# A change to a kernel

A Trainium2 kernel in Tile. Each change is traced through the code before it is run; then its result is given, and at the end why.

## The inputs

From the reference program:

~~~python
D_MODEL = 1024
BATCH = 1
SEQ = 256
DEPTH = 1
CHUNK = 64
Q_BLOCK = 2 * CHUNK
HEAD_DIM = 64
CONV_CH = 256
CONV_W = 3
SB_HEADS = 6
FOX_HEADS = 6
SB_DIM = SB_HEADS * HEAD_DIM
FOX_DIM = FOX_HEADS * HEAD_DIM
D_MIX = CONV_CH + SB_DIM + FOX_DIM
D_IN = 3 * CONV_CH + 3 * SB_DIM + 3 * FOX_DIM + FOX_HEADS
N_MOD = 6
N_EXPERTS = 32
TOP_K = 4
D_EXPERT = D_MODEL
SWIGLU_ALPHA = 1.702
SWIGLU_LIMIT = 7.0
EPS = 1e-6
DEPTH_2 = 2
CTX_LEN = 256
GRID_W = 64
NA_HEADS = 6
NA_WIN_ROWS = 8
NA_WIN_COLS = 16
GLA_HEADS = 4
GLA_DK = 32
GLA_DV = 64
GLA_RANK = 16
GLA_GATE_NORM = 16.0
GLA_CHUNK = 64
GQA_Q_HEADS = 6
GQA_KV_HEADS = 2
GQA_REP = GQA_Q_HEADS // GQA_KV_HEADS
Q_BLOCK_2 = 128
ROPE_THETA = 10000.0
ROPE_AXIS_PAIRS = HEAD_DIM // 4
FFN_HIDDEN = ((8 * D_MODEL + 3 * 256 - 1) // (3 * 256)) * 256
NA_W = NA_HEADS * HEAD_DIM
GLA_KW = GLA_HEADS * GLA_DK
GLA_VW = GLA_HEADS * GLA_DV
GQA_QW = GQA_Q_HEADS * HEAD_DIM
GQA_KVW = GQA_KV_HEADS * HEAD_DIM
LN_EPS = 1e-5
def setup_inputs(seed=0):
    out = dict(first_inputs(seed))
    for name, value in second_inputs(seed + 1).items():
        if name != "x":
            out[name + "_2"] = value
    return out
def setup_inputs(seed=0):
    import zlib
    import numpy as np
    out = dict(_drawn_inputs(seed))
    spreads = {}
    factors = {'sb_q_g': 5.863,
     'sb_k_g': 6.691,
     'fox_q_g': 6.221,
     'fox_k_g': 4.97,
     'router_b': 3.468,
     'b_mlp1': 8.0,
     'b_mlp2': 8.0,
     'ctx_2': 4.228,
     'b_ada_2': 5.556,
     'na_rpb_2': 64.0,
     'gla_wa2_2': 6.472,
     'gla_ba_2': 45.082,
     'gla_norm_w_2': 8.0,
     'gqa_qnorm_w_2': 8.0,
     'gqa_knorm_w_2': 8.0}
    for name, (base, spread) in spreads.items():
        noise = np.random.default_rng([zlib.crc32(name.encode()), seed]).standard_normal(out[name].shape)
        drawn = base * np.exp(spread * noise) if base else spread * noise
        out[name] = jnp.asarray(drawn.astype(out[name].dtype))
    for name, factor in factors.items():
        out[name] = (out[name] * factor).astype(out[name].dtype)
    return out
~~~

## The kernel

This version passes the check below. Parts that the changes do not touch are left out, as marked.

~~~python
import math
from itertools import chain
from contextlib import ExitStack
import numpy as np
import concourse.bass as bass
import concourse.tile as tile
from concourse import mybir
from concourse.masks import make_identity
from concourse._compat import with_exitstack
F32 = mybir.dt.float32
F32R = mybir.dt.float32r
I32 = mybir.dt.int32
# ... lines 13 to 16 left out
AX = mybir.AxisListType
PSUM = bass.MemoryType.PSUM
P = 128
T = 256
D = 1024
KC = 8
NE = 32
EPS = 1e-6
NEG = -1e30
RAWS = 5
SHARE = 2.0
# ... lines 28 to 34 stand in the diff
LN_EPS = 1e-5
ALPHA = 4.0 ** 0.25
GLA_SCALE = 32 ** -0.5
GLA_GATE_NORM = 16.0
class Weights:
    def __init__(self, nc, pool, name, width, raws, halves=0, ahead=2, pool_every=1 << 30, queue=None):
        self.nc, self.pool, self.name, self.width = nc, pool, name, width
        self.raws, self.halves, self.ahead, self.pool_every = raws, halves, ahead, pool_every
        self.queue = queue or nc.sync
        self.order, self.parts = [], {}
        self.used = self.loaded = self.cut = 0
    def plan(self, srcs, split=True, pieces=1):
        for src in srcs:
# ... lines 48 to 50 left out
            m = src.shape[-1] // pieces
            for h in range(pieces):
                self.order.append((src[:, h * m:(h + 1) * m], split))
    def take(self, held=0):
        nc, i = self.nc, self.used
        self.used += 1
        while self.loaded < min(len(self.order), i - held + self.raws):
            src, _ = self.order[self.loaded]
            if callable(src):
                src = src()
            n = src.shape[-1]
            t = self.pool.tile([P, self.width], F32, name=f"{self.name}_raw", bufs=self.raws)
            self.queue.dma_start(t[:, :n], src)
            self.parts[self.loaded] = t[:, :n]
            self.loaded += 1
        while self.cut < min(self.loaded, i + self.ahead):
            r = self.parts[self.cut]
            if self.order[self.cut][1]:
# ... lines 69 to 71 left out
                hi = self.pool.tile([P, self.width], F32R, name=f"{self.name}_hi", bufs=self.halves)[:, :n]
                lo = self.pool.tile([P, self.width], F32R, name=f"{self.name}_lo", bufs=self.halves)[:, :n]
# ... lines 74 to 80 left out
        keep = self.order, self.parts, self.used, self.loaded, self.cut
        self.order, self.parts, self.used, self.loaded, self.cut = [], {}, 0, 0, 0
# ... lines 83 to 86 left out
class Build:
    def __init__(self, ctx, tc, io):
# ... lines 89 to 92 left out
        self.const = ctx.enter_context(tc.tile_pool(name="const", bufs=1))
        self.constants()
    def constants(self):
        nc, p = self.nc, self.const
        nc.scalar.preload_act_table_set("natural_log_exp_and_others")
        ident = p.tile([P, P], F32, name="ident")
        make_identity(nc, ident)
        self.ident = ident
        ones = p.tile([P, P], F32, name="ones")
        nc.gpsimd.memset(ones, 1.0)
        self.ones = ones
# ... lines 104 to 109 left out
        nc.gpsimd.affine_select(tri_gt, ones, [[-1, P]], ALU.is_gt, 0.0, base=0, channel_multiplier=1)
        tri_le = p.tile([P, P], F32, name="tri_le")
        nc.gpsimd.affine_select(tri_le, ones, [[1, P]], ALU.is_ge, 0.0, base=0, channel_multiplier=-1)
        tri_lt = p.tile([P, P], F32, name="tri_lt")
        nc.gpsimd.affine_select(tri_lt, ones, [[1, P]], ALU.is_gt, 0.0, base=0, channel_multiplier=-1)
        self.tri_gt, self.tri_le, self.tri_lt = tri_gt, tri_le, tri_lt
        causal = p.tile([P, P], F32, name="causal")
        iota = p.tile([P, NE], F32, name="iota32")
        nc.gpsimd.iota(iota, [[1, NE]], base=0, channel_multiplier=0, allow_small_or_imprecise_dtypes=True)
        bsel = p.tile([P, NE], F32, name="bsel")
        nc.vector.tensor_reduce(bsel, ident.rearrange("p (j v) -> p v j", j=4), AX.X, ALU.add)
        tmp = causal[:, 0:NE]
        number = p.tile([P, 1], F32, name="number32")
        nc.vector.tensor_tensor(tmp, bsel, iota, op=ALU.mult)
        nc.vector.tensor_reduce(number, tmp, AX.X, ALU.add)
        self.iota, self.bsel, self.number = iota, bsel, number
# ... lines 126 to 135 left out
    def all(steps):
        for _ in steps:
            pass
    def split(self, hi, lo, src):
        self.nc.scalar.activation(hi, src, AF.Copy)
        self.nc.vector.tensor_tensor(lo, src, hi.bitcast(F32), op=ALU.subtract)
    def mm3(self, out, lhs, rhs, start, stop):
        nc = self.nc
        (lh, ll), (rh, rl) = lhs, rhs
# ... lines 145 to 152 stand in the diff
        nc.scalar.activation(out, out, AF.Exp, scale=-0.5)
    def sigmoid(self, out, x):
        nc = self.nc
        nc.scalar.activation(out, x, AF.Exp, scale=-1.0)
        nc.vector.tensor_scalar(out, out, 1e38, None, op0=ALU.min)
        nc.scalar.activation(out, out, AF.Ln, bias=1.0)
        nc.scalar.activation(out, out, AF.Exp, scale=-1.0)
    def silu_cols(self, c, n, tmp, pool, name):
        nc = self.nc
        e = tmp.tile([P, KC, n], F32, name=f"{name}_e")
        nc.scalar.activation(e, c, AF.Exp, scale=-1.0)
# ... lines 164 to 169 left out
    def ada(self, w, sc, nv, out, bias, pool, slabs, ones=()):
        nc = self.nc
        n = len(slabs)
        ps = self.bank()
        for i in range(n):
            k = 0
            while k < KC:
                part = w.take()
                for c in range(0, part.shape[-1], 512):
                    j = k % 4
                    nc.tensor.matmul(ps[32 * j:32 * j + 32], sc[:, k, 12 - nv * i:44 - nv * i], part[:, c:c + 512],
# ... lines 181 to 187 left out
        pt = self.bank()
# ... lines 189 to 196 left out
        for s in slabs:
            if s // 2 in ones:
                nc.gpsimd.tensor_scalar(out[:, :, s * 4:s * 4 + 4], out[:, :, s * 4:s * 4 + 4], 1.0, None, op0=ALU.add)
    def ada_by_hand(self, w, sc, out, bias, pool, s, one=False):
# ... lines 201 to 203 left out
        while k < KC:
            part = w.take()
            for c in range(0, part.shape[-1], 512):
                v = sc[:, k, 12:13]
                if k == 0:
                    nc.vector.tensor_scalar(acc, part[:, c:c + 512], v, None, op0=ALU.mult)
                else:
                    nc.vector.scalar_tensor_tensor(acc, part[:, c:c + 512], v, acc, op0=ALU.mult, op1=ALU.add)
                k += 1
        yield
        ps = self.bank()
        for j in range(4):
            nc.tensor.transpose(ps[:, j * P:(j + 1) * P], acc[:, j * P:(j + 1) * P], self.ident)
        z = out[:, 0, s * 4:s * 4 + 4]
        nc.vector.tensor_reduce(z, ps.rearrange("p (j q) -> p j q", j=4), AX.X, ALU.add)
        nc.vector.tensor_tensor(z, z, bias[:, s * 4:s * 4 + 4], op=ALU.add)
# ... lines 220 to 222 left out
    def headnorm(self, src, out, gains, p2, ps1, tag="ps"):
        nc = self.nc
        for j in range(0, len(src), 2):
            m = min(2, len(src) - j)
            sq = p2.tile([P, 2, T], F32, name="sq", bufs=1)
            for i in range(m):
                nc.scalar.activation(sq[:, i], src[j + i], AF.Square)
            pq = ps1.tile([P, 512], F32, name=tag)
            nc.tensor.matmul(pq[:, 0:m * T], self.blk, sq[:, 0:m], start=True, stop=True)
            nc.scalar.activation(sq[:, 0:m], pq[:, 0:m * T], AF.Ln, bias=self.eps, scale=1.0 / 64)
# ... lines 233 to 244 stand in the diff
            f.plan([io["w_ada_2"][l, s] for l, n in ((0, range(8, 12)), (1, range(4))) for s in n], False, 2)
            vec = p.tile([P, 105], F32, name="vec")
            nc.sync.dma_start(vec, io["vec1"])
            c, n1g, bada, qkg, ong, n2g, cw = (vec[:, 0:8], vec[:, 8:16], vec[:, 16:64], vec[:, 64:68],
                                               vec[:, 68:76], vec[:, 76:84], vec[:, 84:90])
            x = keep["x1"]
            nc.sync.dma_start(x, io["x"])
            rowb = p.tile([P, 38], F32, name="rowb")
            wflog = p.tile([P, KC, 6], F32, name="wflog")
            wr = p.tile([P, KC, NE], F32, name="wr")
            def load_rest():
                nc.sync.dma_start(rowb, io["rowb1"])
                nc.sync.dma_start(wflog, io["w_flog"])
                nc.sync.dma_start(wr, io["router_w"])
# ... lines 259 to 266 stand in the diff
            for k in range(KC):
                nc.scalar.activation(xn[:, k], x[:, k], AF.Square)
                nc.tensor.matmul(d, self.ones, xn[:, k], start=k == 0, stop=k == KC - 1)
            self.rstd(rs, d, D, self.eps)
            for k in range(0, KC, 2):
# ... lines 272 to 279 stand in the diff
                    next(one)
                    next(two)
                    if last:
                        self.all(last)
                    last = one
                    yield 11.8
# ... lines 286 to 304 stand in the diff
                    nc.vector.scalar_tensor_tensor(x[:, k], self.part(acc, k), mod[:, 0, 16 + k:17 + k], x[:, k], op0=ALU.mult, op1=ALU.add)
                    sq.append(p2.tile([P, T], F32, name="sq", bufs=3))
                    nc.scalar.activation(sq[k], x[:, k], AF.Square)
                    if k > 1:
# ... lines 309 to 341 stand in the diff
                        for i in range(4):
# ... lines 343 to 349 stand in the diff
        a1 = p.tile([P, 8], F32, name="a1v")
        nc.vector.scalar_tensor_tensor(a1, mod[:, 0, 8:16], 1.0, n1g, op0=ALU.add, op1=ALU.mult)
        zf = p.tile([P, 2, 6], F32, name="zf")
        pz = [ps.tile([P, 512], F32, name="ps")[:, 0:6] for _ in range(2)]
        def gates(full, k):
            for t in range(2):
                nc.tensor.matmul(pz[t], full[:, t * P:(t + 1) * P], wflog[:, k], start=k == 0, stop=k == KC - 1)
        self.all(self.modulated(xn, mod[:, 0, 0:8], a1, u, p2, gates))
        for t in range(2):
            nc.vector.tensor_tensor(zf[:, t], pz[t], rowb[:, 0:6], op=ALU.add)
        yT = xn
# ... lines 361 to 425 left out
            d = ps.tile([P, 512], F32, name="ps")
# ... lines 427 to 462 left out
    def stick(self, j, qT, kT, v, yT, p2, ps):
# ... lines 464 to 471 left out
            z = ps.tile([P, 512], F32, name="ps")[:, 0:384]
# ... lines 473 to 477 left out
        nc.scalar.activation(t, t, AF.Exp, scale=-1.0)
        nc.scalar.activation(t, t, AF.Ln, bias=1.0)
# ... lines 480 to 487 left out
        for h in range(2):
            rest = ps.tile([P, 512], F32, name="ps")
# ... lines 490 to 497 left out
        o = ps.tile([P, 512], F32, name="ps")
# ... lines 499 to 505 left out
    def fox(self, j, qT, kT, v, qr, kr, yT, p2, ps):
# ... lines 507 to 510 left out
        for h in range(2):
            r = slice(h * 64, h * 64 + 64)
            hd = 2 * j + h
            s = ps.tile([P, 512], F32, name="ps")
            for qc, lo, n in ((1, 0, T), (0, T, P)):
                d = s[:, lo:lo + n]
# ... lines 517 to 519 left out
                nc.tensor.matmul(d[:, n - P:n], self.ident, self.causal, start=False, stop=True)
            nc.vector.tensor_reduce(m[:, h, 0:1], s[:, 0:T], AX.X, ALU.max, negate=True)
            nc.vector.tensor_reduce(m[:, h, 1:2], s[:, T:384], AX.X, ALU.max, negate=True)
            for i, sl in enumerate((slice(0, T), slice(T, 384))):
                nc.scalar.activation(e[:, h, sl], s[:, sl], AF.Exp, bias=m[:, h, i:i + 1], accum_out=su[:, h, i:i + 1])
# ... lines 525 to 527 left out
        for h in range(2):
            for i, sl in enumerate((slice(0, T), slice(T, 384))):
                nc.vector.tensor_scalar(e[:, h, sl], e[:, h, sl], su[:, h, i:i + 1], None, op0=ALU.mult)
        yield 0.0
        for h in range(2):
            pt = ps.tile([P, 512], F32, name="ps")
            for c in range(3):
                nc.tensor.transpose(pt[:, c * P:(c + 1) * P], e[:, h, c * P:(c + 1) * P], self.ident)
            nc.scalar.activation(eT[:, h], pt[:, 0:384], AF.Copy)
        yield 0.4
        o = ps.tile([P, 512], F32, name="ps")
        for c, (a, b, i) in enumerate(((T, 384, 0), (0, P, 0), (P, T, 1))):
            for h in range(2):
                vc = slice((2 * j + h) * 64, (2 * j + h) * 64 + 64)
                nc.tensor.matmul(o[h * 64:h * 64 + 64, 0:P] if c == 0 else o[h * 64:h * 64 + 64, P:T], v[:, i, vc], eT[:, h, a:b],
                                 start=c < 2, stop=c != 1)
        nc.vector.tensor_copy(yT[:, 5 + j], o[:, 0:T])
# ... lines 545 to 576 stand in the diff
        nc.vector.tensor_scalar(slot, slot, -1.0, None, op0=ALU.add)
        nc.vector.reciprocal(s4, s4)
        for t in range(2):
# ... lines 580 to 607 stand in the diff
        for t in range(2):
            nc.tensor.transpose(pt[0:NE, T + t * P:T + (t + 1) * P], keep["gate"][:, t], self.ident)
        slotT = p.tile([NE, T], F32, name="slotT")
        nc.vector.tensor_copy(slotT, pt[0:NE, 0:T])
        nc.scalar.activation(gateT, pt[0:NE, T:512], AF.Copy)
        pt = ps.tile([P, 512], F32, name="m")
        for i, v in enumerate((slotT, gateT)):
            for t in range(2):
                nc.tensor.matmul(pt[:, 64 * i + t * NE:64 * i + (t + 1) * NE], v[:, t * P:(t + 1) * P], perm[0:NE], start=True, stop=True)
        slot, gate = keep["rslot"], keep["rgate"]
        nc.vector.tensor_copy(slot, pt[:, 0:64].rearrange("p (t e) -> p t e", t=2))
        nc.scalar.activation(gate, pt[:, 64:P].rearrange("p (t e) -> p t e", t=2), AF.Copy)
        val = p.tile([P, 2, 16, 6], F32R, name="val")
        tok = p.tile([P, 2, 16], F32, name="tok")
        nc.gpsimd.iota(tok, [[P, 2], [0, 16]], base=1, channel_multiplier=1, allow_small_or_imprecise_dtypes=True)
        for i in (0, 5):
            nc.gpsimd.tensor_copy(val[:, :, :, i], tok)
        for i, u0, u1, r0 in ((1, 0, 16, 0), (3, 0, 8, 24), (3, 8, 16, 16)):
            g, hi = gate[:, :, r0:r0 + u1 - u0], val[:, :, u0:u1, i]
            nc.scalar.activation(hi, g, AF.Copy)
# ... lines 628 to 663 stand in the diff
            number = p.tile([P, T], F32, name="number")
            nc.gpsimd.iota(number, [[1, T]], base=0, channel_multiplier=0, allow_small_or_imprecise_dtypes=True)
            gateT = p.tile([NE, T], F32, name="gateT")
            b2 = [p2.tile([NE, 512], F32, name="b2", tag="yl") for _ in range(2)]
            for hf in range(2):
# ... lines 669 to 677 stand in the diff
            Z = ((0, 64, 0), (64, 64, 0))
            units = [(X, (u, 24 + u)) for u in range(8)] + [(Y, (8 + u, 16 + u)) for u in range(8)]
            def weights(ids):
                at = lambda src, e, *i: (lambda: src[(bass.ds(e(), 1),) + i].rearrange("a p c -> p (a c)"))
                out = [at(io["w_mlp1"], e, c, h) for c in range(4) for h in range(2) for e in ids]
                return out + [at(io["w_mlp2"], e, j) for j in range(4) for e in ids]
            def expert(r):
                reg = []
                def get():
                    if not reg:
                        reg.append(nc.values_load(keep["ids"][0:1, r:r + 1], engines=[mybir.EngineType.SP], min_val=0, max_val=NE - 1))
                    return reg[0]
                return get
            def across(xs, out):
                pt = ps.tile([P, 512], F32, name="m")
                for i in range(4):
                    nc.tensor.transpose(pt[:, i * P:(i + 1) * P], xs[:, i * P:(i + 1) * P], self.ident)
                nc.scalar.activation(out, pt, AF.Copy)
            def held(kind, slots):
                rows = p2.tile([P, 2, P], F32R, name="rows")
                for t in range(2):
                    for lo, n, e in kind:
                        nc.vector.tensor_scalar(rows[:, t, lo:lo + n], keep["place"][:, lo - first0(kind, e):lo - first0(kind, e) + n],
                                                slots(t, e), None, op0=ALU.is_equal)
                return rows
            def first0(kind, e):
                return min(lo for lo, _, d in kind if d == e)
            def inward(rows):
                xT = p2.tile([P, KC, P], F32, name="xT", bufs=1)
                for h in range(2):
                    pt = ps.tile([P, 512], F32, name="m")
                    for i in range(4):
                        c = slice((4 * h + i) * P, (4 * h + i + 1) * P)
                        for t in range(2):
                            for z in range(2):
                                nc.tensor.matmul(pt[:, i * P:(i + 1) * P], keep["h2"][z][:, t, c], rows[:, t], start=t + z == 0, stop=t + z == 2)
# ... lines 714 to 755 left out
                    nc.vector.scalar_tensor_tensor(x[:, k + i], d[:, i * T:(i + 1) * T], keep["gate2"][:, k + i:k + i + 1], x[:, k + i],
                                                   op0=ALU.mult, op1=ALU.add)
# ... lines 758 to 783 left out
            def unit(kind, n, xT, bl, behind=None, ahead=None):
                aT = p2.tile([P, KC, P], F32, name="aT", bufs=1)
                waiting = None
                for b in range(2):
                    u = []
                    for v in range(2):
# ... lines 790 to 792 left out
                        if waiting is not None and v == 0:
# ... lines 794 to 841 left out
            most = nc.values_load(keep["most"][0:1, 0:1], min_val=0, max_val=T)
            with tc.tile_pool(name="past", bufs=1) as pf, tc.If(most > 0):
                ctr = pf.tile([P, 1], F32, name="ctr")
                nc.vector.memset(ctr, 0.0)
                ids = pf.tile([P, NE], F32, name="idsf")
                nc.gpsimd.iota(ids, [[1, NE]], base=0, channel_multiplier=0, allow_small_or_imprecise_dtypes=True)
                place = pf.tile([P, 2, P], F32, name="placef")
# ... lines 849 to 851 left out
                cap = pf.tile([P, NE], F32, name="capf")
# ... lines 853 to 855 left out
                    nc.vector.tensor_tensor(keep["rslot"][:, t], keep["rslot"][:, t], cap, op=ALU.subtract)
                with tc.For_i(0, NE, 1) as i:
# ... lines 858 to 862 left out
                        nc.vector.tensor_tensor(both[:, t], keep["rslot"][:, t], one, op=ALU.mult)
                        nc.vector.tensor_tensor(both[:, 2 + t], keep["rgate"][:, t], one, op=ALU.mult)
# ... lines 865 to 869 left out
                    for v in range(2):
                        with tc.If(past > v * P):
                            after = w.apart(weights([lambda: expert_id]))
                            rows = pf.tile([P, 2, P], F32, name="rowsf")
                            held_r = pf.tile([P, 2, P], F32R, name="rowsr")
                            val = pf.tile([P, 2, 2], F32, name="valf")
                            pt = ps.tile([P, 512], F32, name="m")
# ... lines 877 to 882 left out
                            lg = pf.tile([P, 2], F32, name="lgf")
# ... lines 884 to 913 left out
        for n, shape in (("vec2", [P, 16 + 96 + 6 + 64]), ("ba_rows", [P, 2, 2 * P]), ("wa2", [32, 2, 2 * P]),
                         ("rot", [P, P]), ("cs", [P, 2, T]), ("tri64", [P, 2, 2 * P])):
# ... lines 916 to 928 left out
    def ada2(self, w, l, slabs, pool):
        nv, out, bias = self.mod2_args(l)
        return self.ada(w, self.sc2, nv, out, bias, pool, slabs, (1, 4))
    def modulated(self, x, shift, scale, u, p2, also=None, normed=None):
        nc = self.nc
        uh, ul = u
        if normed:
            row, centre = normed
# ... lines 937 to 952 left out
    def weave(self, gens, fill=None, share=0.0):
# ... lines 954 to 1002 left out
    def projections(self, l, s, u, o, w, p2, ps, tag, full, done):
# ... lines 1004 to 1010 left out
        def to(out, scale=1.0):
# ... lines 1012 to 1016 left out
        def rotated(*srcs):
            for t in srcs if s == 0 else ():
                pr = ps.tile([P, 512], F32, name=tag)
                nc.tensor.matmul(pr[:, 0:T], c2["rot"], t, start=True, stop=True)
                tmp = p2.tile([P, T], F32, name="rope")
# ... lines 1022 to 1043 left out
        nc.scalar.activation(lt, lt, AF.Exp, scale=-1.0)
        nc.scalar.activation(lt, lt, AF.Ln, bias=1.0)
# ... lines 1046 to 1089 left out
    def attend(self, units, yh, yl, p2, ps, tag):
        nc = self.nc
        live, bias = {}, {}
        def ahead(n):
            if n < len(units) and units[n]["bias"] is not None:
                bias[n] = p2.tile([P, 2, T], F32, name="bias")
                nc.sync.dma_start(bias[n], units[n]["bias"])
        ahead(0)
        for n in range(len(units) + 2):
# ... lines 1099 to 1119 left out
            if 0 <= n - 1 < len(units):
# ... lines 1121 to 1126 left out
                for h in range(2):
                    pt = ps.tile([P, 512], F32, name=tag)
# ... lines 1129 to 1144 left out
    def part(acc, k):
        return acc[k // 2][:, k % 2 * T:(k % 2 + 1) * T] if isinstance(acc, list) else acc[:, k]
    def columns(self, acc, y, ks, first, last, w, ps, tag, after=None):
# ... lines 1148 to 1174 left out
        def sums(z, k, last=False):
# ... lines 1176 to 1210 left out
    def affine(self, mod, i, l, which, p):
        nc = self.nc
        shift, scale = mod[:, 24 * i:24 * i + 8], mod[:, 24 * i + 8:24 * i + 16]
# ... lines 1214 to 1219 left out
    def ffn(self, u, w, acc, p, p2, ps, tag, after=None, beside=None):
# ... lines 1221 to 1223 left out
        for j in range(FC):
# ... lines 1225 to 1238 left out
            hh = p.tile([P, T], F32R, name="hh", bufs=4)
            hl = p.tile([P, T], F32R, name="hl", bufs=4)
# ... lines 1241 to 1250 left out
    def context(self, w, ps, tag, saved):
        nc, tc, io = self.nc, self.tc, self.io
        one = lambda n: tc.tile_pool(name=n, bufs=1, side="right")
        two = lambda n: tc.tile_pool(name=n, bufs=2, side="right")
# ... lines 1255 to 1283 left out
        mod = [m[:, 1] for m in self.mod2]
# ... lines 1285 to 1319 left out
    def latent(self, w, x, saved, out, ps, tag):
        nc, tc, io = self.nc, self.tc, self.io
        one = lambda n: tc.tile_pool(name=n, bufs=1)
        two = lambda n: tc.tile_pool(name=n, bufs=2)
        with one("l1") as p, two("l2") as p2:
            def halves(*names):
                return [p.tile([P, KC, T], F32R, name=n) for n in names]
            for l in range(2):
                mod = self.mod2[l][:, 0]
# ... lines 1329 to 1345 left out
                with one("lf") as pf, two("lf2") as pf2:
                    rest = iter(())
                    if l == 0:
                        g = Weights(nc, pf, "g", 2048, 4)
                        g.plan([io["w_ada_2"][1, s] for s in range(4, 12)], False, 2)
                        _, m, bias = self.mod2_args(1)
                        rest = chain(*(self.ada_by_hand(g, self.sc2, m, bias, pf2, s, s // 2 == 4) for s in range(4, 12)))
# ... lines 1353 to 1373 left out
    def gla_states(self, o, p2, ps, tag):
# ... lines 1375 to 1387 left out
        pk = ps.tile([P, 512], F32, name=tag)
# ... lines 1389 to 1402 left out
    def gla(self, l, s, o, kv, yh, yl, p, p2, ps, tag, done):
# ... lines 1404 to 1433 left out
        for n in range(7):
# ... lines 1435 to 1440 left out
            rb, rc = bc(Bv[:, :, 0, m - 1:m]), bc(Cv[:, :, 1, 0:1])
# ... lines 1442 to 1448 left out
            mask = c2["levels"][:, n:n + 1].to_broadcast([P, 2, P])
# ... lines 1450 to 1475 left out
        nc.scalar.activation(sg, sg, AF.Exp, scale=-1.0)
        nc.scalar.activation(sg, sg, AF.Ln, bias=1.0)
# ... lines 1478 to 1483 left out
        for c in range(2):
            for j in range(2):
                for h in (2 * c, 2 * c + 1):
                    d = po[c][h % 2 * 64:h % 2 * 64 + 64, j * P:(j + 1) * P]
                    hv = slice(h * 64, h * 64 + 64)
                    nc.tensor.matmul(d, glv[:, j, hv], AT[:, 0, j, h], start=True, stop=False)
                    nc.tensor.matmul(d, glv[:, 1 - j, hv], AT[:, 1, 1 - j, h], start=False, stop=s == 1)
                    if s == 0:
                        r = slice(h * 32, h * 32 + 32)
# ... lines 1493 to 1500 left out
    def along(self, c):
        self.credit += c
        while self.credit > 0:
            d = next(self.side, None)
            if d is None:
                self.credit = -1e9
            else:
                self.credit -= d
    def last(self, x, w, saved, out):
        w.queue, w.pool_every = self.nc.sync, POOLX
        with self.tc.tile_pool(name="lps", bufs=8, space=PSUM) as ps:
            self.bank = lambda: ps.tile([P, 512], F32, name="ps")
            self.latent(w, x, saved, out, ps, "ps")
@with_exitstack
def tile_model(ctx, tc, io, out):
    b = Build(ctx, tc, io)
    nc, p = tc.nc, b.const
    x = p.tile([P, KC, T], F32, name="x1")
    saved = [{}, {}]
# ... lines 1520 to 1537 stand in the diff
def cols(v):
    v = np.asarray(v)
    return np.ascontiguousarray(v.reshape(-1, P).T)
def kmajor(w):
    n, m = w.shape
    return np.ascontiguousarray(w.reshape(n // P, P, m).transpose(1, 0, 2).reshape(P, -1))
def lay1(i):
# ... lines 1545 to 1561 left out
    wa = np.asarray(i["w_ada"])[0]
    o["w_ada"] = np.stack([kmajor(wa[:, s * 512:(s + 1) * 512]) for s in range(12)])
    wo = np.asarray(i["w_out"])[0].reshape(KC, P, D)[[*MIXED]]
    o["w_out"] = np.ascontiguousarray(wo.reshape(4, 2, P, D).transpose(0, 2, 1, 3)).reshape(4, P, 2048)
    return o
def laym(i):
# ... lines 1568 to 1570 left out
    w2 = np.asarray(i["w_mlp2"])[0].reshape(NE, 4, 2, P, D).transpose(0, 1, 3, 2, 4)
# ... lines 1572 to 1576 left out
def lay2(i):
# ... lines 1578 to 1587 left out
    wa = np.zeros((32, 2, 2, P), np.float32)
# ... lines 1589 to 1603 left out
    rows = [*range(0, 640), *(640 + h for h in ga)]
# ... lines 1605 to 1609 left out
    wa = np.asarray(i["w_ada_2"])
# ... lines 1611 to 1640 left out
def kernel(**inputs):
# ... lines 1642 to 1646 left out
    io = {n: nc.dram_tensor(f"in_{n}", a.shape, mybir.dt.from_np(a.dtype), kind="ExternalInput").ap() for n, a in arrays.items()}
# ... lines 1648 to 1652 left out
~~~

## The check

Each version is built for the chip and then run in the instruction-level simulator with its race detector on. The run must end, and the outputs must be finite and agree with the reference within bounds. A version can fail by a data race, a semaphore race, a deadlock, NaN or inf, wrong values, a read of memory that it has not written, or a refusal by the build. The simulator fills memory that was never written with NaN and refuses most reads of bytes that still belong to an earlier tile. Tile gives a tile its slot at its first write; tiles of one tag take their slots in the order in which the code first writes them, while other ready work may be reordered; a deadlock over slots is found when the kernel is built.

## Change 1, to the kernel above

~~~diff
--- before.py
+++ after.py
@@ -28,7 +28,7 @@
 FILL = 0.9
 POOLA = 3
 POOLX = 2
-AHEAD = 0, 0, 0
+MORE = 0
 CAPS = ((0, 8), 96), ((8, 24), 64), ((24, 32), 32)
 FC = 22
 MIXED = 2, 3, 4, 5, 0, 1, 6, 7
@@ -145,8 +145,8 @@
         nc.tensor.matmul(out, lh, rh, start=start, stop=False)
         nc.tensor.matmul(out, lh, rl, start=False, stop=False)
         nc.tensor.matmul(out, ll, rh, start=False, stop=stop)
-    def times(self, out, x, row, op=ALU.mult):
-        self.nc.vector.tensor_tensor(out, x, row.rearrange("p (o t) -> p o t", o=1).to_broadcast(x.shape), op=op)
+    def times(self, out, x, row, op=ALU.mult, engine=None):
+        (engine or self.nc.vector).tensor_tensor(out, x, row.rearrange("p (o t) -> p o t", o=1).to_broadcast(x.shape), op=op)
     def rstd(self, out, ssq, n, eps):
         nc = self.nc
         nc.scalar.activation(out, ssq, AF.Ln, bias=eps, scale=1.0 / n)
@@ -233,12 +233,10 @@
             nc.scalar.activation(sq[:, 0:m], sq[:, 0:m], AF.Exp, scale=-0.5)
             for i in range(m):
                 nc.vector.scalar_tensor_tensor(out[j + i], src[j + i], gains(j + i), sq[:, i], op0=ALU.mult, op1=ALU.mult)
-    def block1(self, keep, w, pc, late):
+    def block1(self, keep, w, pc, pf):
         nc, tc, io = self.nc, self.tc, self.io
-        slabs = ExitStack()
-        pf = slabs.enter_context(tc.tile_pool(name="fw", bufs=2, side="right"))
         with tc.tile_pool(name="a1", bufs=1) as p, tc.tile_pool(name="aps", bufs=6, space=PSUM) as ps:
-            f = Weights(nc, pf, "f", 2048, 4)
+            f = self.f = Weights(nc, pf, "f", 2048, 4)
             f.plan([io["w_ada"][s] for s in range(4)], False, 2)
             for s in range(8):
                 f.plan([io["w_ada"][4 + s], io["w_ada_2"][0, s]], False, 2)
@@ -259,8 +257,7 @@
                 self.block2_constants(pc, p)
             sc = self.silu_cols(c.rearrange("p (k n) -> p k n", n=1), 1, p, p, "sc")
             mod = p.tile([P, 1, 48], F32, name="mod")
-            u = [p.tile([P, KC, T], F32R, name=n) for n in ("hh", "hl")]
-            hh, hl = u
+            u = hh, hl = keep["u"]
             xn = p.tile([P, KC, T], F32, name="xn")
             rs = p.tile([P, T], F32, name="rs")
             d = ps.tile([P, 512], F32, name="ps")[:, 0:T]
@@ -272,8 +269,8 @@
                 self.times(xn[:, k:k + 2], x[:, k:k + 2], rs)
             self.all(self.ada(f, sc, 1, mod, bada, pf, range(4)))
             load_rest()
+            two = chain(*(self.ada2(f, l, r, pf) for l, r in ((0, range(6)), (0, range(6, 12)), (1, range(4)))))
             def fill():
-                two = chain(*(self.ada2(f, 0, r, pf) for r in (range(6), range(6, 12))))
                 last = None
                 for s in range(4, 12):
                     one = self.ada_by_hand(f, sc, mod, bada, pf, s)
@@ -286,19 +283,28 @@
                 self.all(last)
                 for _ in two:
                     yield 5.9
-                for _ in self.ada2(f, 1, range(4), pf):
-                    yield 5.9
             fill = fill()
-            def more(n=1):
-                for _ in range(n):
-                    if next(fill, None) is None:
-                        break
             with tc.tile_pool(name="ai", bufs=1) as pi, tc.tile_pool(name="ai2", bufs=2) as p2:
                 self.mixed(x, xn, u, w, mod, n1g, qkg, ong, cw, rowb, wflog, fill, pi, p2, ps)
             with tc.tile_pool(name="at", bufs=1) as pt, tc.tile_pool(name="at2", bufs=2) as p2:
+                while f.used < 40:
+                    next(fill)
+                shift, scale = mod[:, 0, 24:32], mod[:, 0, 32:40]
                 a2 = pt.tile([P, 8], F32, name="a2v")
-                nc.vector.scalar_tensor_tensor(a2, mod[:, 0, 32:40], 1.0, n2g, op0=ALU.add, op1=ALU.mult)
+                nc.vector.scalar_tensor_tensor(a2, scale, 1.0, n2g, op0=ALU.add, op1=ALU.mult)
+                nc.vector.tensor_copy(keep["gate2"], mod[:, 0, 40:48])
+                each = lambda v: v.rearrange("p (k o) -> p k o", o=1).to_broadcast([P, KC, NE])
+                wa = pt.tile([P, KC, NE], F32, name="wra")
+                nc.gpsimd.tensor_tensor(wa, wr, each(shift), op=ALU.mult)
+                part = pt.tile([P, NE], F32, name="rshift")
+                nc.vector.tensor_reduce(part, wa.rearrange("p k e -> p e k"), AX.X, ALU.add)
+                const = pt.tile([P, NE], F32, name="rconst")
+                d = self.bank()
+                nc.tensor.matmul(d[:, 0:NE], self.ones, part, start=True, stop=True)
+                nc.vector.tensor_tensor(const, d[:, 0:NE], rowb[:, 6:38], op=ALU.add)
+                nc.gpsimd.tensor_tensor(wa, wr, each(a2), op=ALU.mult)
                 acc = [ps.tile([P, 512], F32, name="ps") for _ in range(4)]
+                pl = [ps.tile([P, 512], F32, name="ps")[:, 0:NE] for _ in range(2)]
                 d = self.bank()[:, 0:T]
                 sq = []
                 def residual(k):
@@ -309,33 +315,37 @@
                         summed(k - 2)
                 def summed(k):
                     nc.tensor.matmul(d, self.ones, sq[k], start=k == 0, stop=k == KC - 1)
+                    for t in range(2) if k < KC - 1 else ():
+                        routed(k, t)
+                def routed(k, t):
+                    nc.tensor.matmul(pl[t], x[:, k, t * P:(t + 1) * P], wa[:, k], start=k == 0, stop=k == KC - 1)
                 for g in range(4):
                     self.all(self.columns(acc, lambda k: (hh[:, k], hl[:, k]), MIXED[2 * g:2 * g + 2], MIXED[0], MIXED[-1], w, ps, "ps", residual if g == 3 else None))
                     if g < 3:
-                        more()
+                        for _ in range(MORE):
+                            next(fill, None)
                 for k in (KC - 2, KC - 1):
                     summed(k)
-                more(1 << 30)
-                slabs.close()
-                h2p = late.enter_context(tc.tile_pool(name="h2", bufs=1, side="right"))
-                keep["h2"] = [h2p.tile([P, 2, D], F32R, name=n) for n in ("h2h", "h2l")]
+                for t in range(2):
+                    routed(KC - 1, t)
                 w.queue, w.pool_every = nc.scalar, 1
-                self.along(AHEAD[0])
                 self.rstd(rs, d, D, self.eps)
+                h2 = xn
+                for k in range(0, KC, 2):
+                    self.times(h2[:, k:k + 2], x[:, k:k + 2], rs, engine=nc.gpsimd)
+                pr = [ps.tile([P, 512], F32, name="ps") for _ in range(2)]
                 lg = pt.tile([P, 2, NE], F32, name="lg")
-                pl = [ps.tile([P, 512], F32, name="ps")[:, 0:NE] for _ in range(2)]
-                h2 = xn
+                for t in range(2):
+                    nc.tensor.transpose(pr[t][:, 0:P], rs[:, t * P:(t + 1) * P], self.ident)
+                rc = pt.tile([P, 2], F32, name="rs_col")
+                for t in range(2):
+                    nc.vector.tensor_copy(rc[:, t:t + 1], pr[t][:, 0:1])
+                    nc.vector.scalar_tensor_tensor(lg[:, t], pl[t], rc[:, t:t + 1], const, op0=ALU.mult, op1=ALU.add)
+                places = self.route(lg, keep, pt, ps)
+                next(places)
                 for k in range(KC):
-                    if k % 2 == 0:
-                        self.times(h2[:, k:k + 2], x[:, k:k + 2], rs)
-                    nc.vector.tensor_scalar(h2[:, k], h2[:, k], a2[:, k:k + 1], mod[:, 0, 24 + k:25 + k], op0=ALU.mult, op1=ALU.add)
-                    for t in range(2):
-                        nc.tensor.matmul(pl[t], h2[:, k, t * P:(t + 1) * P], wr[:, k], start=k == 0, stop=k == KC - 1)
-                for t in range(2):
-                    nc.vector.tensor_tensor(lg[:, t], pl[t], rowb[:, 6:38], op=ALU.add)
-                nc.vector.tensor_copy(keep["gate2"], mod[:, 0, 40:48])
-                self.along(AHEAD[1])
-                self.route(lg, keep, pt, ps)
+                    nc.scalar.activation(h2[:, k], h2[:, k], AF.Identity, bias=shift[:, k:k + 1], scale=a2[:, k:k + 1])
+                self.all(places)
                 for g in range(2):
                     for t in range(2):
                         d = ps.tile([P, 512], F32, name="ps")
@@ -343,7 +353,7 @@
                             nc.tensor.transpose(d[:, i * P:(i + 1) * P], h2[:, 4 * g + i, t * P:(t + 1) * P], self.ident)
                         c = slice(g * 512, (g + 1) * 512)
                         self.split(keep["h2"][0][:, t, c], keep["h2"][1][:, t, c], d)
-                self.along(AHEAD[2])
+        return fill
     def mixed(self, x, xn, u, w, mod, n1g, qkg, ong, cw, rowb, wflog, fill, p, p2, ps):
         nc = self.nc
         hh, hl = u
@@ -545,32 +555,59 @@
         yield 0.8
     def route(self, lg, keep, p, ps1):
         nc = self.nc
+        iota, bsel, number = self.iota, self.bsel, self.number
         top = p.tile([P, 2, 8], F32, name="top")
         idx = p.tile([P, 2, 8], U32, name="idx")
         idf = p.tile([P, 2, 8, 1], F32, name="idf")
-        e4 = p.tile([P, 2, 4, 1], F32, name="e4")
-        s4 = p.tile([P, 2], F32, name="s4")
-        nm = p.tile([P, 2], F32, name="nm")
         oh = p.tile([P, 2, 4, NE], F32, name="oh")
         mask = p.tile([P, 2, NE], F32, name="mask")
-        gate, slot = keep["gate"], keep["slot"]
         for t in range(2):
             nc.vector.max(top[:, t], lg[:, t])
             nc.vector.max_index(idx[:, t], top[:, t], lg[:, t])
         nc.vector.tensor_copy(idf[:, :, :, 0], idx)
-        each = self.iota.rearrange("p (o e) -> p o e", o=1).to_broadcast([P, 4, NE])
+        each = iota.rearrange("p (o e) -> p o e", o=1).to_broadcast([P, 4, NE])
         for t in range(2):
             nc.vector.tensor_tensor(oh[:, t], each, idf[:, t, 0:4].to_broadcast([P, 4, NE]), op=ALU.is_equal)
         nc.vector.tensor_reduce(mask, oh.rearrange("p t i e -> p t e i"), AX.X, ALU.add)
         ps = ps1.tile([P, 512], F32, name="ps")
-        nc.tensor.matmul(ps[:, 64:96], self.ones, mask[:, 0], start=True, stop=False)
-        nc.tensor.matmul(ps[:, 64:96], self.ones, mask[:, 1], start=False, stop=True)
+        nc.tensor.matmul(ps[:, 0:NE], self.ones, mask[:, 0], start=True, stop=False)
+        nc.tensor.matmul(ps[:, 0:NE], self.ones, mask[:, 1], start=False, stop=True)
+        cnt = p.tile([P, NE], F32, name="cnt")
+        nc.vector.tensor_copy(cnt, ps[:, 0:NE])
+        tmp = p.tile([P, 2, NE], F32, name="rk_t")
+        own = p.tile([P, 1], F32, name="rk_o")
+        nc.vector.tensor_tensor(tmp[:, 0], bsel, cnt, op=ALU.mult)
+        nc.vector.tensor_reduce(own, tmp[:, 0], AX.X, ALU.add)
+        nc.vector.tensor_scalar(tmp[:, 0], cnt, own, None, op0=ALU.is_equal)
+        nc.vector.scalar_tensor_tensor(tmp[:, 0], iota, number, tmp[:, 0], op0=ALU.is_lt, op1=ALU.mult)
+        nc.vector.tensor_scalar(tmp[:, 1], cnt, own, None, op0=ALU.is_gt)
+        rank = p.tile([P, 1], F32, name="rk_r")
+        nc.vector.tensor_reduce(rank, tmp, AX.XY, ALU.add)
+        perm = keep["perm"]
+        nc.vector.tensor_scalar(perm, iota, rank, None, op0=ALU.is_equal)
+        pt = ps1.tile([P, 512], F32, name="ps")
+        nc.tensor.matmul(pt[0:1, 0:NE], number[0:NE], perm[0:NE], start=True, stop=True)
+        nc.tensor.matmul(pt[0:1, NE:2 * NE], own[0:NE], perm[0:NE], start=True, stop=True)
+        nc.vector.tensor_copy(keep["ids"], pt[0:1, 0:NE])
+        yield
+        cap = p.tile([P, NE], F32, name="cap")
+        for (lo, hi), n in CAPS:
+            nc.gpsimd.memset(cap[:, lo:hi], float(n))
+        nc.vector.tensor_tensor(tmp[0:1, 0], pt[0:1, NE:2 * NE], cap[0:1], op=ALU.subtract)
+        nc.vector.tensor_scalar(tmp[0:1, 0], tmp[0:1, 0], 0.0, None, op0=ALU.max)
+        nc.vector.tensor_copy(keep["over"], tmp[0:1, 0])
+        nc.vector.tensor_reduce(tmp[0:1, 1, 0:1], tmp[0:1, 0], AX.X, ALU.max)
+        nc.vector.tensor_copy(keep["most"], tmp[0:1, 1, 0:1])
+        ps = ps1.tile([P, 512], F32, name="ps")
         nc.tensor.matmul(ps[:, 0:NE], self.tri_lt, mask[:, 0], start=True, stop=True)
         nc.tensor.matmul(ps[:, NE:2 * NE], self.ones, mask[:, 0], start=True, stop=False)
         nc.tensor.matmul(ps[:, NE:2 * NE], self.tri_lt, mask[:, 1], start=False, stop=True)
-        nc.vector.tensor_copy(keep["cnt"], ps[:, 64:96])
+        e4 = p.tile([P, 2, 4, 1], F32, name="e4")
+        s4 = p.tile([P, 2], F32, name="s4")
+        nm = p.tile([P, 2], F32, name="nm")
+        gate, slot = keep["gate"], keep["slot"]
         for t in range(2):
-            nc.gpsimd.tensor_scalar(nm[:, t:t + 1], top[:, t, 0:1], -1.0, None, op0=ALU.mult)
+            nc.vector.tensor_scalar(nm[:, t:t + 1], top[:, t, 0:1], -1.0, None, op0=ALU.mult)
             nc.scalar.activation(e4[:, t, :, 0], top[:, t, 0:4], AF.Exp, bias=nm[:, t:t + 1], accum_out=s4[:, t:t + 1])
         nc.vector.tensor_tensor(slot, ps[:, 0:2 * NE].rearrange("p (t e) -> p t e", t=2), mask, op=ALU.mult)
         nc.vector.tensor_tensor(slot, slot, mask, op=ALU.add)
@@ -580,28 +617,9 @@
             nc.vector.tensor_scalar(e4[:, t, :, 0], e4[:, t, :, 0], s4[:, t:t + 1], None, op0=ALU.mult)
             nc.vector.tensor_tensor(oh[:, t], oh[:, t], e4[:, t].to_broadcast([P, 4, NE]), op=ALU.mult)
         nc.vector.tensor_reduce(gate, oh.rearrange("p t i e -> p t e i"), AX.X, ALU.add)
-    def ranked(self, keep, perm, gateT, p, ps):
-        nc = self.nc
-        iota, bsel, number = self.iota, self.bsel, self.number
-        cnt = keep["cnt"]
-        tmp = p.tile([P, 2, NE], F32, name="rk_t")
-        own = p.tile([P, 1], F32, name="rk_o")
-        nc.vector.tensor_tensor(tmp[:, 0], bsel, cnt, op=ALU.mult)
-        nc.vector.tensor_reduce(own, tmp[:, 0], AX.X, ALU.add)
-        nc.vector.tensor_scalar(tmp[:, 0], cnt, own, None, op0=ALU.is_equal)
-        nc.vector.scalar_tensor_tensor(tmp[:, 0], iota, number, tmp[:, 0], op0=ALU.is_lt, op1=ALU.mult)
-        nc.vector.tensor_scalar(tmp[:, 1], cnt, own, None, op0=ALU.is_gt)
-        rank = p.tile([P, 1], F32, name="rk_r")
-        nc.vector.tensor_reduce(rank, tmp, AX.XY, ALU.add)
-        nc.vector.tensor_scalar(perm, iota, rank, None, op0=ALU.is_equal)
-        pt = ps.tile([P, 512], F32, name="m")
-        nc.tensor.matmul(pt[0:1, 0:NE], number[0:NE], perm[0:NE], start=True, stop=True)
-        nc.tensor.matmul(pt[0:1, NE:2 * NE], own[0:NE], perm[0:NE], start=True, stop=True)
-        nc.vector.tensor_copy(keep["ids"], pt[0:1, 0:NE])
-        cap = p.tile([P, NE], F32, name="cap")
-        for (lo, hi), n in CAPS:
-            nc.gpsimd.memset(cap[:, lo:hi], float(n))
-        nc.vector.tensor_tensor(tmp[0:1, 0], pt[0:1, NE:2 * NE], cap[0:1], op=ALU.subtract)
+    def ranked(self, keep, gateT, p, ps):
+        nc = self.nc
+        perm = keep["perm"]
         pt = ps.tile([P, 512], F32, name="m")
         for t in range(2):
             nc.tensor.transpose(pt[0:NE, t * P:(t + 1) * P], keep["slot"][:, t], self.ident)
@@ -628,36 +646,31 @@
             nc.gpsimd.tensor_tensor(val[:, :, u0:u1, i + 1], g, hi.bitcast(F32), op=ALU.subtract)
         yield
         lists, gates = keep["lists"], keep["gates"]
-        for u0 in (0, 8):
+        for u0 in (0, 4, 8, 12):
             pt = ps.tile([P, 512], F32, name="m")
-            h = slice(u0, u0 + 8)
-            rows = p.tile([P, 2, 8, P], F32R, name="rows8")
-            for lo, n, r0 in ((0, 96, 0), (96, 32, 24)) if u0 == 0 else ((0, 64, 8), (64, 64, 16)):
+            h = slice(u0, u0 + 4)
+            rows = p.tile([P, 2, 4, P], F32R, name="rows4")
+            n = 96 if u0 < 8 else 64
+            for lo, m, r0 in ((0, n, u0), (n, P - n, (24 if u0 < 8 else 8) + u0)):
                 for t in range(2):
-                    nc.vector.tensor_tensor(rows[:, t, :, lo:lo + n],
-                                            keep["place"][:, 0:n].rearrange("p (o n) -> p o n", o=1).to_broadcast([P, 8, n]),
-                                            slot[:, t, r0:r0 + 8].rearrange("p (u o) -> p u o", o=1).to_broadcast([P, 8, n]), op=ALU.is_equal)
-            for u in range(8):
+                    nc.vector.tensor_tensor(rows[:, t, :, lo:lo + m],
+                                            keep["place"][:, 0:m].rearrange("p (o n) -> p o n", o=1).to_broadcast([P, 4, m]),
+                                            slot[:, t, r0:r0 + 4].rearrange("p (u o) -> p u o", o=1).to_broadcast([P, 4, m]), op=ALU.is_equal)
+            for u in range(4):
                 for t in range(2):
                     nc.tensor.matmul(pt[:, 8 * u:8 * u + 6], rows[:, t, u], val[:, t, u0 + u], start=t == 0, stop=t == 1)
-            v = pt[:, 0:64].rearrange("p (u n) -> p u n", n=8)
+            v = pt[:, 0:32].rearrange("p (u n) -> p u n", n=8)
             nc.vector.tensor_scalar(lists[:, h], v[:, :, 0], -1.0, None, op0=ALU.add)
-            n = 64 if u0 else 96
-            low = p.tile([P, 8], F32, name="low", bufs=2)
+            low = p.tile([P, 4], F32, name="low", bufs=2)
             for lo, hi, i in ((0, n, 1), (n, P, 3)):
                 nc.vector.tensor_copy(low[lo:hi], v[lo:hi, :, i + 1])
                 nc.vector.tensor_tensor(gates[lo:hi, h], v[lo:hi, :, i], low[lo:hi], op=ALU.add)
-        nc.vector.tensor_scalar(tmp[0:1, 0], tmp[0:1, 0], 0.0, None, op0=ALU.max)
-        nc.vector.tensor_copy(keep["over"], tmp[0:1, 0])
-        nc.vector.tensor_reduce(tmp[0:1, 1, 0:1], tmp[0:1, 0], AX.X, ALU.max)
-        nc.vector.tensor_copy(keep["most"], tmp[0:1, 1, 0:1])
     def experts(self, keep):
         nc, tc, io = self.nc, self.tc, self.io
         with tc.tile_pool(name="m1", bufs=1) as p, tc.tile_pool(name="m2", bufs=2) as p2, \
              tc.tile_pool(name="mps", bufs=2, space=PSUM) as ps, tc.tile_pool(name="mw", bufs=2) as pw:
             w = Weights(nc, pw, "m", 2048, RAWS)
-            for n, shape, dt in (("rslot", [P, 2, NE], F32), ("rgate", [P, 2, NE], F32), ("ids", [1, NE], I32), ("over", [1, NE], I32),
-                                 ("most", [1, 1], I32), ("lists", [P, 16], F32), ("gates", [P, 16], F32), ("place", [P, P], F32)):
+            for n, shape, dt in (("rslot", [P, 2, NE], F32), ("rgate", [P, 2, NE], F32), ("lists", [P, 16], F32), ("gates", [P, 16], F32), ("place", [P, P], F32)):
                 keep[n] = p.tile(shape, dt, name=n)
             x = keep["x1"]
             nc.gpsimd.iota(keep["place"], [[1, P]], base=0, channel_multiplier=0, allow_small_or_imprecise_dtypes=True)
@@ -669,9 +682,9 @@
                 nc.scalar.dma_start(b2[hf], io["b_mlp2"][:, hf * 512:(hf + 1) * 512])
             b1h = p.tile([P, 512], F32R, name="b1h")
             b1l = p.tile([P, 512], F32R, name="b1l")
-            perm = p.tile([P, NE], F32, name="permk")
+            perm = keep["perm"]
             pr = tc.tile_pool(name="rk", bufs=1)
-            rank = self.ranked(keep, perm, gateT, pr.__enter__(), ps)
+            rank = self.ranked(keep, gateT, pr.__enter__(), ps)
             next(rank)
             X = ((0, 64, 0), (64, 32, 0), (96, 32, 1))
             Y = ((0, 64, 0), (64, 64, 1))
@@ -1520,18 +1533,28 @@
     with tc.tile_pool(name="b2c", bufs=1) as pc:
         with tc.tile_pool(name="keep", bufs=1) as pk:
             keep = {"x1": x}
-            for n, shape in (("cnt", [P, NE]), ("gate2", [P, 8]), ("gate", [P, 2, NE]), ("slot", [P, 2, NE])):
-                keep[n] = pk.tile(shape, F32, name=n)
+            for n, shape, dt in (("perm", [P, NE], F32), ("gate2", [P, 8], F32), ("gate", [P, 2, NE], F32), ("slot", [P, 2, NE], F32),
+                                 ("ids", [1, NE], I32), ("over", [1, NE], I32), ("most", [1, 1], I32)):
+                keep[n] = pk.tile(shape, dt, name=n)
             with tc.tile_pool(name="w2", bufs=2) as pw:
                 w = Weights(nc, pw, "w", 1024, 4, 4, ahead=3, pool_every=POOLA)
                 w.plan([io["w_in"][i] for i in range(12)], True, 2)
                 w.plan([io["w_out"][s] for s in range(4)], True, 2)
                 for l, full in ((0, True), (1, False), (0, True), (1, True)):
                     b.plan2(w, l, full)
-                with tc.tile_pool(name="cps", bufs=2, space=PSUM) as ps, ExitStack() as late:
+                with tc.tile_pool(name="cps", bufs=2, space=PSUM) as ps, tc.tile_pool(name="hp", bufs=1) as ph:
                     b.bank = lambda: ps.tile([P, 512], F32, name="c")
-                    b.side, b.credit = b.context(w, ps, "c", saved), 0.0
-                    b.block1(keep, w, pc, late)
+                    keep["u"] = [ph.tile([P, KC, T], F32R, name=n) for n in ("hh", "hl")]
+                    keep["h2"] = [z.rearrange("p (t k) c -> p t (k c)", t=2) for z in keep["u"]]
+                    def side():
+                        with tc.tile_pool(name="fw", bufs=2, side="right") as pf:
+                            rest = b.block1(keep, w, pc, pf)
+                            yield 0.0
+                            b.f.queue = nc.scalar
+                            yield from rest
+                        yield from b.context(w, ps, "c", saved)
+                    b.side, b.credit = side(), 0.0
+                    next(b.side)
                     for step in b.experts(keep):
                         b.along(SHARE if step is None else 1e9)
                 b.last(x, w, saved, out)
~~~

### Trace

1. The hunks in order.
 - `AHEAD` becomes `MORE = 0`; `times` gains `engine`.
 - `block1` receives `pf`; `hh, hl` move to pool `hp`; `keep["h2"]` becomes a view of them.
 - `two` gains the third `ada2`, and `fill` loses its closing loop.
 - `at`: a loop on `f.used`, `gate2` copied early, `wa`, `const`, `pl` filled during the residual, `rs_col`, `lg`, `h2` on GpSimd and ScalarE.
 - `route` absorbs the ranking and becomes a generator; `ranked` shrinks; `rows8` becomes `rows4`.
 - `keep` gains `perm`, `ids`, `over`, `most`. A generator `side` runs block 1, then the rest of the slabs, then the context.

2. The view: `z.rearrange("p (t k) c -> p t (k c)", t=2)` of [128, 8, 256] gives [128, 2, 1024], the old `h2` shape and dtype F32R. The last readers of `hh, hl` in block 1 are the matmuls of `columns`. The `split` writes follow in program order on the same tiles, and Tile orders that write-after-read. `hp` closes after the experts loop, so the later readers in `inward` still see it.

3. Do the slabs line up? Plans give 4·2 = 8 pieces, then 8·(2+2) = 32 (40 in all), then 8·2 = 16 (56). A piece is 2048 wide, four `k`, so each by-hand slab takes two. Each trip of `fill` takes two for `one`, and two for `two` if `ada` yields once per slab (its lines 181 to 187 are left out). The first trip ends at 12, the fourth at 24, the eighth at 40. `two` then continues with slabs 8..11 and l=1 slabs 0..3, the planned order.

4. Is `mod` complete when `f.used` reaches 40? In a trip the code runs `next(one)`, `next(two)`, `self.all(last)`, `last = one`, `yield`. Trip 8 takes the pieces of s=11, finishes s=10, and leaves s=11 at its `yield`, before the transposes and `z = out[:, 0, s * 4:s * 4 + 4]`. So columns 44:48 are written only by the ninth `next(fill)`. With `used == 40` exactly, `while f.used < 40` stops one step short, and `tensor_copy(keep["gate2"], mod[:, 0, 40:48])` would read columns 44:48 unwritten. The finish would moreover run later from `side`, after pool `a1`, holding `mod` and `bada`, has closed.

5. Whether that state arises depends on how far `mixed` drives `fill`; those lines and `weave` are left out. The old code gives a lower bound: it read `mod[:, 0, 32:40]` straight after `mixed` with no step between. Slab 9 finishes in trip 7, so `mixed` makes at least seven steps. Seven or eight fail here; nine or more give `used >= 42`, if the following `two` step takes another slab, and are safe. `shift` (24:32) and `scale` (32:40) are safe in every case. This place stays open.

6. Banks of tag `ps`, six slots. `acc` takes four at the first trips of `columns`; `pl` takes two at `routed(0, 0)` and `routed(0, 1)`, reached from `residual(2)` at g == 3. That is six, provided `columns` with a list opens none of its own (its lines are left out). `pr` is written after the `acc` readers in `residual` are issued, so its slots come free. `route` then adds `ps` and `pt`: `pr`, `pl`, `ps`, `pt` are six at most.

7. Banks of tag `c`, two slots. A suspended `ada2` may hold one. The `const` bank takes the other and is released by the vector add; the square-sum `d` follows, first written in `summed(0)`, with no `fill` step in between since `MORE` is 0. No third holder appears. `summed` looks up `d` when called, at which time it names the square sum.

8. Accumulation. `pl[0]` and `pl[1]` are separate tiles, hence separate banks; `start` at k = 0, `stop` at k = 7. `summed` skips routing for k = 7 and the loop after it issues `routed(KC - 1, t)`. First 0, middle 3, last 7: each once. In `route`, `pt[0:1, 0:NE]` and `pt[0:1, NE:2 * NE]` are complete single matmuls in one bank; by the Trainium skill's PSUM page a start clears status bits, not data, so the first result survives the second.

9. Values. `wa` holds wr·shift, is reduced over k to `part`, and the ones matmul sums it over partitions; with the bias that is `const`. GpSimd then rewrites `wa` as wr·a2, ordered after the reduce that read it. Logits become rstd·Σ x·a2·wr + const, the same algebra. `rs` repeats one row on all partitions, so column 0 of its transpose is the rstd per token.

10. Operands. The GpSimd calls name `wr`, `wa`, `x`, `rs`, `h2`, all SBUF. `scalar_tensor_tensor` for `lg` takes one PSUM tensor, `pl[t]`, with `rc` and `const` in SBUF, within the single-PSUM-input rule. `AF.Identity` with [P, 1] bias and scale is a form the Trainium skill's ScalarE page allows, identity being filler in every table set.

11. New names. `perm`, `ids` are written before `route` yields; `over`, `most`, `slot`, `gate` before `self.all(places)` ends; `experts` and `ranked` read them later under the same names. The removed `tmp` lines of `ranked` reappear in `route`, and `cap` is filled there by its memsets before the subtraction.

12. `rows4`. u0 = 0: n = 96, r0 = 0 and 24. u0 = 4: 4 and 28. u0 = 8: n = 64, r0 = 8 and 16. u0 = 12: 12 and 20. These match `(u, 24 + u)` and `(8 + u, 16 + u)`. Partition starts are 0, 64 and 96; `val[:, t, u0 + u]` and `lists[:, h]` agree.

13. The side generator. `fw` outlives block 1, so suspended `ada2` buffers stay allocated, and it closes before `context` opens its right-hand pools. Are `sc2` and the `mod2_args` bias gone with `a1`? `latent` uses both much later, which shows that they do not live there. The `self.along` calls inside block 1 are removed, so the running generator is not re-entered from printed code.

14. Queue order. At take i, `f` loads up to piece i+3, needing the slot of i−1, whose readers are already issued. Moving later loads to `nc.scalar` puts no wait ahead of its own producer. Space: `rows4` halves 8 KiB to 4 KiB, `h2` now shares the 16 KiB of `hh, hl`, while `fw` remains on the right early in the experts; the total cannot be formed.

15. Weighing. Everything visible closes except step 4, a guard one step short that matters only if `mixed` leaves exactly seven or eight of its steps done. That would be a read of unwritten `mod` columns, seen first. With the slabs woven through all of `mixed`, nine or more steps look somewhat likelier. The riskiest new access is the early `gate2` copy, closed only by `self.all(last)` on the ninth step. The forecast is a pass, with real doubt.

Verdict before the run: it passes the check (chance of passing: 62 in 100).

### Result

The version read memory that it had not written, or went out of bounds.

~~~text
RuntimeError: Attempt to read data for sbuf tensor mod_139 (id: 34) accessed memory that's partially uninitialized
~~~

## Trying a fix

Step 4 found it: `mod_139` (id 34) is `mod`, and "partially uninitialized" fits the `gate2` copy of columns 40:48, with 44:48 pending at `f.used == 40`. The guard must pass 40, since piece 41 is taken only after `self.all(last)`; that also finishes slab 11 inside `a1`.

~~~diff
--- before.py
+++ after.py
@@ -288,5 +288,5 @@
                 self.mixed(x, xn, u, w, mod, n1g, qkg, ong, cw, rowb, wflog, fill, pi, p2, ps)
             with tc.tile_pool(name="at", bufs=1) as pt, tc.tile_pool(name="at2", bufs=2) as p2:
-                while f.used < 40:
+                while f.used <= 40:
                     next(fill)
                 shift, scale = mod[:, 0, 24:32], mod[:, 0, 32:40]
~~~

The ninth step of `fill` runs `self.all(last)` before `two` takes another slab, so columns 44:48 are written before the copy, and `side` later touches only `ada2` work. The slab's transposes take the second bank of tag `c`, as in earlier trips. New risk is small: `used` goes to about 42 of 56. Space during the experts and left-out lines of `ada` could still hide a second fault. Chance of passing: 80 in 100.

The patched version passed the check.

The pass confirms that slab 11's finish was missing before the `gate2` copy; the patched version was not run on a chip. The patch cures the fault. Where `mixed` leaves 36 or 40 pieces used, the ninth step also issues one more `ada2` slab before the router's preparation. A `next(fill)` after the old guard would finish slab 11 in these cases too. That piece 41 waits for `self.all(last)` rests on `ada`'s left-out lines.

## Why change 1 failed

The check's rule decides: every byte that a `tensor_copy` reads must have been written. `ada_by_hand` takes its pieces before its `yield` and writes `z` after it, so a count of pieces used proves the fetch and not the write.

In the passing kernel the `gate2` copy stood after `more(1 << 30)`, which exhausted `fill`.

On a chip, by the code, `gate2[:, 4:8]` would hold whatever SBUF held, and those columns scale the expert output added to `x`.

The trace in hindsight. Step 4 described the failing state exactly, and step 5 rightly left open whether it arises. Step 15 then went wrong: "nine or more steps look somewhat likelier" was a guess about how far `mixed` drives `fill`, with nothing printed behind it, and the forecast of a pass rested on it.

The printed guard argues the other way. Its loop does work only if `mixed` stops below 40 pieces, and at four pieces a trip from 8 it then halts on exactly 40. If `mixed` left exactly 40, it does nothing and fails too. So the old guard never protected columns 44:48: safety rested wholly on `mixed` having gone past trip eight, and in that case the loop was not needed. The patched version removes that dependence, because its guard does not stop at 40.

To carry over. When a drain of a generator is replaced by a guard on a progress counter, check at the exact value where the guard stops that the last stage's write, not only its input fetch, has been issued before the moved read.
